# MoE routing phase: direct hi/lo split of the normalised activations, gather regrouped by feature half, softmax and window copies rescheduled

A Trainium2 kernel in Tile, reviewed for correctness before it was run.

## The reference

~~~python
import jax, jax.numpy as jnp
from jax import lax
import numpy as np
D_MODEL = 1024
BATCH = 1
SEQ = 256
DEPTH = 2
D_CONV = D_MODEL // 2
D_POOL = D_MODEL // 2
CONV_K = 31
POOL_WINDOWS = (2, 4, 8, 16)
N_POOL_GROUPS = len(POOL_WINDOWS)
POOL_GROUP = D_POOL // N_POOL_GROUPS
POOL_OUT_GROUP = D_MODEL // N_POOL_GROUPS
N_BRANCHES = 2
D_IN = 2 * D_CONV + D_POOL + N_BRANCHES * D_MODEL
N_EXPERT_GROUPS = 4
EXPERTS_PER_GROUP = 8
N_EXPERTS = N_EXPERT_GROUPS * EXPERTS_PER_GROUP
TOP_K = 2
D_EXPERT = D_MODEL // 4
N_MOD = 6
EPS = 1e-6
kernel_name = "hybrid_conformer_pool_hmoe_adaln"
def rms_norm(x, g):
    xf = x.astype(jnp.float32)
    y = xf * lax.rsqrt(jnp.mean(xf * xf, axis=-1, keepdims=True) + EPS)
    return (y * g.astype(jnp.float32)).astype(x.dtype)
def layer_norm(x, g, b):
    xf = x.astype(jnp.float32)
    mu = jnp.mean(xf, axis=-1, keepdims=True)
    var = jnp.mean(jnp.square(xf - mu), axis=-1, keepdims=True)
    y = (xf - mu) * lax.rsqrt(var + EPS)
    return (y * g.astype(jnp.float32) + b.astype(jnp.float32)).astype(x.dtype)
def modulate(h, shift, scale):
    return h * (1 + scale[:, None, :]) + shift[:, None, :]
def conformer_conv_branch(u, conv_w, conv_b, ln_g, ln_b, w_pw, b_pw):
    a, g = jnp.split(u, 2, axis=-1)
    v = a * jax.nn.sigmoid(g)
    v = lax.conv_general_dilated(
        v, conv_w[:, None, :], window_strides=(1,), padding=[(CONV_K - 1, 0)],
        dimension_numbers=("NWC", "WIO", "NWC"), feature_group_count=D_CONV) + conv_b
    v = jax.nn.silu(layer_norm(v, ln_g, ln_b))
    return v @ w_pw + b_pw
def causal_window_mean(u, w):
    s_len = u.shape[1]
    cs = jnp.cumsum(u.astype(jnp.float32), axis=1)
    shifted = jnp.pad(cs, ((0, 0), (w, 0), (0, 0)))[:, :s_len]
    count = jnp.minimum(jnp.arange(1, s_len + 1), w).astype(jnp.float32)
    return ((cs - shifted) / count[None, :, None]).astype(u.dtype)
def pool_branch(u, pool_w, pool_scale):
    b, s, _ = u.shape
    ug = u.reshape(b, s, N_POOL_GROUPS, POOL_GROUP)
    pooled = jnp.stack([causal_window_mean(ug[:, :, gi], w)
                        for gi, w in enumerate(POOL_WINDOWS)], axis=2) - ug
    y = jnp.einsum("bsgc,gco->bsgo", pooled, pool_w).reshape(b, s, D_MODEL)
    return y * pool_scale
def hierarchical_moe(h, w_rg, b_rg, w_re, b_re, w_g, w_u, w_d):
    b, s, d = h.shape
    t = h.reshape(b * s, d)
    n_tok = t.shape[0]
    group_probs = jax.nn.softmax((t @ w_rg + b_rg).astype(jnp.float32), axis=-1)
    p_group, g_idx = lax.top_k(group_probs, 1)
    exp_logits = (t @ w_re + b_re).astype(jnp.float32).reshape(n_tok, N_EXPERT_GROUPS, EXPERTS_PER_GROUP)
    in_group = jnp.take_along_axis(exp_logits, g_idx[:, :, None], axis=1)[:, 0]
    p_exp, e_idx = lax.top_k(jax.nn.softmax(in_group, axis=-1), TOP_K)
    weights = p_group * p_exp / jnp.sum(p_exp, axis=-1, keepdims=True)
    expert_id = g_idx * EXPERTS_PER_GROUP + e_idx
    combine = jnp.sum(jax.nn.one_hot(expert_id, N_EXPERTS, dtype=jnp.float32) * weights[..., None],
                      axis=1).astype(h.dtype)
    out = jnp.zeros_like(t)
    for gi in range(N_EXPERT_GROUPS):
        sl = slice(gi * EXPERTS_PER_GROUP, (gi + 1) * EXPERTS_PER_GROUP)
        act = jax.nn.silu(jnp.einsum("td,edh->teh", t, w_g[sl])) * jnp.einsum("td,edh->teh", t, w_u[sl])
        out = out + jnp.einsum("teh,ehd->td", act * combine[:, sl, None], w_d[sl])
    return out.reshape(b, s, d)
def setup_inputs(seed: int = 0) -> dict:
    key = jax.random.key(seed)
    ks = jax.random.split(key, 24)
    f32 = jnp.float32
    nrm = lambda k, shape, scale: (jax.random.normal(k, shape, f32) * scale)
    return {
        "x": nrm(ks[0], (BATCH, SEQ, D_MODEL), 1.0),
        "c": nrm(ks[1], (BATCH, D_MODEL), 1.0),
        "mixer_norm_g": 1.0 + nrm(ks[2], (DEPTH, D_MODEL), 0.05),
        "w_ada": nrm(ks[3], (DEPTH, D_MODEL, N_MOD * D_MODEL), 0.5 * D_MODEL ** -0.5),
        "b_ada": nrm(ks[4], (DEPTH, N_MOD * D_MODEL), 0.02),
        "w_in": nrm(ks[5], (DEPTH, D_MODEL, D_IN), D_MODEL ** -0.5),
        "conv_w": nrm(ks[6], (DEPTH, CONV_K, D_CONV), CONV_K ** -0.5),
        "conv_b": nrm(ks[7], (DEPTH, D_CONV), 0.02),
        "conv_ln_g": 1.0 + nrm(ks[8], (DEPTH, D_CONV), 0.05),
        "conv_ln_b": nrm(ks[9], (DEPTH, D_CONV), 0.02),
        "w_conv_out": nrm(ks[10], (DEPTH, D_CONV, D_MODEL), D_CONV ** -0.5),
        "b_conv_out": nrm(ks[11], (DEPTH, D_MODEL), 0.02),
        "pool_w": nrm(ks[12], (DEPTH, N_POOL_GROUPS, POOL_GROUP, POOL_OUT_GROUP), POOL_GROUP ** -0.5),
        "pool_scale": 1.0 + nrm(ks[13], (DEPTH, D_MODEL), 0.1),
        "w_out": nrm(ks[14], (DEPTH, D_MODEL, D_MODEL), D_MODEL ** -0.5),
        "ffn_norm_g": 1.0 + nrm(ks[15], (DEPTH, D_MODEL), 0.05),
        "w_router_group": nrm(ks[16], (DEPTH, D_MODEL, N_EXPERT_GROUPS), D_MODEL ** -0.5),
        "b_router_group": nrm(ks[17], (DEPTH, N_EXPERT_GROUPS), 0.01),
        "w_router_expert": nrm(ks[18], (DEPTH, D_MODEL, N_EXPERTS), D_MODEL ** -0.5),
        "b_router_expert": nrm(ks[19], (DEPTH, N_EXPERTS), 0.01),
        "w_expert_gate": nrm(ks[20], (DEPTH, N_EXPERTS, D_MODEL, D_EXPERT), D_MODEL ** -0.5),
        "w_expert_up": nrm(ks[21], (DEPTH, N_EXPERTS, D_MODEL, D_EXPERT), D_MODEL ** -0.5),
        "w_expert_down": nrm(ks[22], (DEPTH, N_EXPERTS, D_EXPERT, D_MODEL), D_EXPERT ** -0.5),
        "final_norm_g": 1.0 + nrm(ks[23], (D_MODEL,), 0.05),
    }
def reference(x, c, mixer_norm_g, w_ada, b_ada, w_in, conv_w, conv_b, conv_ln_g, conv_ln_b,
              w_conv_out, b_conv_out, pool_w, pool_scale, w_out, ffn_norm_g,
              w_router_group, b_router_group, w_router_expert, b_router_expert,
              w_expert_gate, w_expert_up, w_expert_down, final_norm_g):
    c_act = jax.nn.silu(c)
    for l in range(DEPTH):
        mod = c_act @ w_ada[l] + b_ada[l]
        sh1, sc1, g1, sh2, sc2, g2 = jnp.split(mod, N_MOD, axis=-1)
        h = modulate(rms_norm(x, mixer_norm_g[l]), sh1, sc1)
        proj = h @ w_in[l]
        u_conv = proj[..., :2 * D_CONV]
        u_pool = proj[..., 2 * D_CONV:2 * D_CONV + D_POOL]
        gate_a, gate_b = jnp.split(jax.nn.sigmoid(proj[..., 2 * D_CONV + D_POOL:]), N_BRANCHES, axis=-1)
        y_a = conformer_conv_branch(u_conv, conv_w[l], conv_b[l], conv_ln_g[l], conv_ln_b[l],
                                    w_conv_out[l], b_conv_out[l])
        y_b = pool_branch(u_pool, pool_w[l], pool_scale[l])
        mixed = gate_a * y_a + gate_b * y_b
        x = x + g1[:, None, :] * (mixed @ w_out[l])
        h2 = modulate(rms_norm(x, ffn_norm_g[l]), sh2, sc2)
        x = x + g2[:, None, :] * hierarchical_moe(h2, w_router_group[l], b_router_group[l],
                                                  w_router_expert[l], b_router_expert[l],
                                                  w_expert_gate[l], w_expert_up[l], w_expert_down[l])
    return rms_norm(x, final_norm_g)
_drawn_inputs = setup_inputs
def setup_inputs(seed=0):
    import zlib
    import numpy as np
    out = dict(_drawn_inputs(seed))
    spreads = {}
    factors = {'mixer_norm_g': 2.668,
     'conv_b': 5.169,
     'conv_ln_g': 3.905,
     'conv_ln_b': 7.336,
     'b_conv_out': 6.111,
     'b_router_group': 25.222,
     'b_router_expert': 19.291}
    for name, (base, spread) in spreads.items():
        noise = np.random.default_rng([zlib.crc32(name.encode()), seed]).standard_normal(out[name].shape)
        drawn = base * np.exp(spread * noise) if base else spread * noise
        out[name] = __import__('jax').numpy.asarray(drawn.astype(out[name].dtype))
    for name, factor in factors.items():
        out[name] = (out[name] * factor).astype(out[name].dtype)
    return out
~~~

## The kernel before

This version passed the check below.

Parts that the change does not touch are left out, as marked.

~~~python
from contextlib import ExitStack
import concourse.bass as bass
import concourse.tile as tile
from concourse import mybir
from concourse._compat import with_exitstack
F32 = mybir.dt.float32
F32R = mybir.dt.float32r
BF = mybir.dt.bfloat16
I32 = mybir.dt.int32
U32 = mybir.dt.uint32
AF = mybir.ActivationFunctionType
OP = mybir.AluOpType
AX = mybir.AxisListType
E = mybir.EngineType
PSUM = bass.MemoryType.PSUM
P = 128
D = 1024
KC = D // P
SEQ = 256
TT = SEQ // P
DEPTH = 2
DCONV = 512
CONV_K = 31
WINDOWS = (2, 4, 8, 16)
NG = 4
EPG = 8
NE = NG * EPG
DE = 256
EPS = 1e-6
CAP = 64
SPC = 256
NCHUNK = SEQ * 2 // SPC
LAST = SEQ * 2 - CAP
RING = 14
SPARE = {"X0": ("mixers", 84), "wh": ("mixers", 84), "hT": ("mixers", 24), "bigA": ("routed", 84), "bigB": ("routed", 84)}
RC = 8 + NE
BIG = 3.0e38
LEAD = 2
START = {0: ((0, 0), 0, 1, 4, 2, 5, 3, 6, 7, (0, 1), (1, 0), (1, 1)),
         1: ((0, 0), (0, 1), 0, 1, 4, 2, 5, 3, 6, 7, (1, 0), (1, 1))}
DIV_DVE = {0, 1, 2, 3}
FILL = (12, 24)
TAPS1, TAPS2 = 7, 6
ON_DVE = {2, 4, 6, 8, 30, 32, 34, 35, 36, 38}
@with_exitstack
def trunk(ctx, tc, x, c, mixer_norm_g, w_ada, b_ada, w_in, conv_w, conv_b, conv_ln_g, conv_ln_b,
# ... lines 47 to 50 left out
    cst = ctx.enter_context(tc.tile_pool(name="cst", bufs=1))
    ring = ctx.enter_context(tc.tile_pool(name="ring", bufs=RING))
    work = ctx.enter_context(tc.tile_pool(name="work", bufs=1))
    two = ctx.enter_context(tc.tile_pool(name="two", bufs=2))
    psA = ctx.enter_context(tc.tile_pool(name="psA", bufs=2, space=PSUM))
    psB = ctx.enter_context(tc.tile_pool(name="psB", bufs=2, space=PSUM))
    psT = ctx.enter_context(tc.tile_pool(name="psT", bufs=1, space=PSUM))
    psD = ctx.enter_context(tc.tile_pool(name="psD", bufs=3, space=PSUM))
    def pa(shape):
        return psA.tile(shape, F32, name="pa", tag="pa")
    def pb(shape):
        return psB.tile(shape, F32, name="pb", tag="pb")
    def pt(shape):
        return psT.tile(shape, F32, name="pt", tag="pt")
    def pd(shape):
        return psD.tile(shape, F32, name="pd", tag="pd")
# ... lines 67 to 79 left out
    def room(key, q):
        if sum(k not in finished for k in held) < RING:
            held[key] = 1
            return ring.tile([P, 2048], F32, name="wt", tag="wt")
        if q is not None:
            for tag, (when, last) in SPARE.items():
                if state[when] >= key[1] and q < last and spare.get(tag) in (None, *finished):
                    spare[tag] = key
                    return work.tile([P, 2048], F32, name="wx", tag=tag)
# ... lines 89 to 167 left out
    cT = cst.tile([P, KC], F32, name="cT")
    nc.scalar.dma_start(out=cT, in_=c[0].rearrange("(p k) -> p k", k=KC))
    xs = cst.tile([P, TT, D], F32, name="xs")
    for tt in range(TT):
        nc.scalar.dma_start(out=xs[:, tt, :], in_=x[0, tt * P:(tt + 1) * P, :])
    idc = cst.tile([P, P + 4], F32, name="idc")
    ident = idc[:, 2:P + 2]
    ones = cst.tile([P, P], F32, name="ones")
    tri = cst.tile([P, P], BF, name="tri")
    onesb = cst.tile([P, P], BF, name="onesb")
    Q = cst.tile([P, 2, P], F32, name="Q")
    jmp = work.tile([P, P], I32, name="jmp", tag="xn")
# ... lines 180 to 187 left out
    io64 = cst.tile([P, NE], F32, name="io64")
    ioq = cst.tile([P, NE // 2, 2], F32, name="ioq")
    iob = cst.tile([P, NE // 2], F32, name="iob")
    iog = cst.tile([P, NG, EPG], F32, name="iog")
    io32 = cst.tile([P, NE], F32, name="io32")
    io256 = cst.tile([P, SPC], F32, name="io256")
# ... lines 194 to 200 left out
    mhalf = cst.tile([P, 2], F32, name="mhalf")
    nc.vector.memset(mhalf, -0.5)
    deps = cst.tile([P, 1], F32, name="deps")
    nc.vector.memset(deps, EPS)
    rc16 = cst.tile([P, 4, 16], F32, name="rc16")
    io16 = cst.tile([P, 16], F32, name="io16")
# ... lines 207 to 211 left out
    cact = cst.tile([P, KC], F32, name="cact")
    cb = cst.tile([P, KC, 32], F32, name="cb")
    nc.scalar.activation(cact, cT, AF.Silu)
    nc.vector.tensor_copy(cb, cact[:, :, None].to_broadcast([P, KC, 32]))
    L = [{} for _ in range(DEPTH)]
    def small_ada(l):
        s = L[l]
        s["bcol"] = cst.tile([P, 6, KC], F32, name=f"bcol{l}")
        small.append((s["bcol"], b_ada[l].rearrange("(m p k) -> p m k", p=P, k=KC)))
        for nm, v in (("mg", mixer_norm_g), ("fg", ffn_norm_g)):
            s[nm] = cst.tile([P, KC], F32, name=f"{nm}{l}")
            small.append((s[nm], v[l].rearrange("(p k) -> p k", k=KC)))
        for nm in ("A1", "B1", "A2", "B2"):
            s[nm] = cst.tile([P, KC], F32, name=f"{nm}{l}")
    def small_mix(l):
        s = L[l]
        rt = work.tile([P, 2 * P + D], F32, name="rows", tag="hT")
# ... lines 229 to 239 left out
        s["wr"] = wr = work.tile([P, KC, RC], F32, name="wr")
# ... lines 241 to 243 left out
        s["br"] = work.tile([P, RC], F32, name="br")
# ... lines 245 to 248 left out
    def vec_cols(l):
# ... lines 250 to 253 left out
        col = work.tile([P, 152], F32, name="cols")
# ... lines 255 to 271 left out
    def ada_gen(l, m):
# ... lines 273 to 284 left out
        part = two.tile([P, 512], F32, name="part", bufs=3)
# ... lines 286 to 291 left out
        def fin():
            if row:
                s["g1" if m == 2 else "g2"] = g = work.tile([P, D], F32, name="gb")
# ... lines 295 to 310 left out
        pending.append((m, fin))
    def square(tt, h, dst, ss):
        hs = slice(h * 512, (h + 1) * 512)
        nc.scalar.activation(dst[:, hs], xs[:, tt, hs], AF.Square, scale=float(D) ** -0.5, accum_out=ss[:, h:h + 1])
    def rms_scale(tt, ss):
        sm = two.tile([P, 1], F32, name="sm")
        nc.vector.scalar_tensor_tensor(sm, ss[:, 0:1], ss[:, 1:2], deps, op0=OP.add, op1=OP.add)
        rs = two.tile([P, 1], F32, name="rs", bufs=4)
# ... lines 319 to 324 left out
    def mixer(l, mix, norm, g1):
        s = L[l]
        xn, rss = norm
        hT = [work.tile([P, KC, SEQ], F32R, name="hhl", tag=t) for t in ("bigA", "bigB")]
# ... lines 329 to 337 left out
        def modulate(kp):
            if kp % 2 == 0:
                st["ft"] = (mix, work)[kp // 2].tile([P, 4, SEQ], F32, name="hf", tag=("acc", "t1")[kp // 2])
            f = st["f", kp] = st["ft"][:, 2 * (kp % 2):2 * (kp % 2) + 2, :]
            for kk in range(2):
# ... lines 343 to 346 left out
                else:
                    nc.vector.tensor_scalar(f[:, kk, :], hps[kp][:, kk, :], s["A1"][:, k:k + 1], s["B1"][:, k:k + 1],
                                            op0=OP.mult, op1=OP.add)
        def divide(kp):
            f = st["f", kp]
            ks = slice(2 * kp, 2 * kp + 2)
# ... lines 353 to 355 left out
        vpad = work.tile([P, 4, 30 + SEQ], F32, name="vpad")
        upad = work.tile([P, 4, 16 + SEQ], F32, name="upad", tag="gb")
# ... lines 358 to 361 left out
        bufs = [tuple(work.tile([P, 2, 1024], F32R, name=nm, tag=tag) for nm, tag in pair)
                for pair in ((("whi0", "wh"), ("wlo0", "wl0")), (("whi1", "xn"), ("wlo1", "wl1")))]
        sp = {}
        def do_split(n, hf):
# ... lines 366 to 369 left out
            if n == 19 and hf == 0:
                bufs.append(tuple(work.tile([P, 2, 1024], F32R, name=nm, tag=tag)
# ... lines 372 to 436 left out
        def pool_sum(i):
            if i == 0:
                st["pw"] = work.tile([P, 7, n16], F32, name="pw", tag="hT")
# ... lines 440 to 443 left out
        def pool_mean(i):
            if i == 0:
                st["pooled"] = work.tile([P, 4, SEQ], F32, name="pooled", tag="t1")
# ... lines 447 to 452 left out
        def pool_out(m2):
            pw = tiles["pw", l]
            p = (pt if m2 % 2 else pd)([P, 2, SEQ])
            for q in range(2):
                nc.tensor.matmul(p[:, q, :], pw[:, m2, q * P:(q + 1) * P], st["pooled"][:, m2, :],
# ... lines 458 to 462 left out
        def total(src):
            t = two.tile([P, 2, SEQ], F32, name="lt", tag="part", bufs=3)
            nc.vector.tensor_tensor(t, src[:, :2, :], src[:, 2:, :], op=OP.add)
            nc.vector.tensor_tensor(t[:, 0, :], t[:, 0, :], t[:, 1, :], op=OP.add)
            return t[:, 0, :]
        def ln_a():
            t = total(acc)
            pm = pd([P, SEQ])
            nc.tensor.matmul(pm, ones, t, start=True, stop=True)
            nc.vector.scalar_tensor_tensor(acc, pm[:, None, :].to_broadcast([P, 4, SEQ]), -1.0 / DCONV, acc,
                                           op0=OP.mult, op1=OP.add)
            sq = work.tile([P, 4, SEQ], F32, name="sq", tag="vpad")
            nc.scalar.activation(sq, acc, AF.Square)
            st["sq"] = total(sq)
        def ln_b():
# ... lines 478 to 481 left out
            ve = two.tile([P, TT], F32, name="ve")
            nc.vector.tensor_scalar(ve, pv, 1.0 / DCONV, EPS, op0=OP.mult, op1=OP.add)
            rs = two.tile([P, TT], F32, name="rs2")
            nc.gpsimd.tensor_tensor(rs, ve, mhalf, op=OP.pow)
            rb = work.tile([P, TT, P], F32, name="rb", tag="vpad")
            for tt in range(TT):
                nc.vector.tensor_scalar(rb[:, tt, :], ones, rs[:, tt:tt + 1], None, op0=OP.mult)
            st["rb"] = rb
        def ln_c():
            pr = pd([P, SEQ])
            for tt in range(TT):
                nc.tensor.matmul(pr[:, tt * P:(tt + 1) * P], st["rb"][:, tt, :], ident, start=True, stop=True)
            nc.vector.tensor_tensor(acc, acc, pr[:, None, :].to_broadcast([P, 4, SEQ]), op=OP.mult)
            ah = work.tile([P, 4, SEQ], F32R, name="ah", tag="vpad")
            al = work.tile([P, 4, SEQ], F32R, name="al", tag="t1")
            for j in range(4):
                nc.scalar.activation(acc[:, j, :], acc[:, j, :], AF.Silu, bias=s["lb"][:, j:j + 1],
                                     scale=s["lg"][:, j:j + 1])
                nc.scalar.copy(ah[:, j, :], acc[:, j, :])
                nc.vector.tensor_tensor(al[:, j, :], acc[:, j, :], ah[:, j, :].bitcast(F32), op=OP.subtract)
            st["ah"], st["al"] = ah, al
        lates = (z for a in late[l] for z in ada_gen(*a))
        with tc.manual_schedule(engines={E.PE, E.DVE, E.Activation, E.Pool}):
# ... lines 505 to 512 left out
            sg = work.tile([P, 4, SEQ], F32, name="sg", tag="t1")
            acc = mix.tile([P, 4, SEQ], F32, name="acc")
            for n in range(14):
                if n == 6:
                    st["mixed"] = work.tile([P, 8, SEQ], F32, name="mixed", tag="X0")
                if n == 11:
                    st["ga"] = work.tile([P, 8, SEQ], F32, name="ga", tag="hT")
                for hf in range(2):
                    mms(n, hf, ln_b if (n, hf) == (13, 1) else None)
                    if n == 0 and hf == 1:
                        vec_cols(l)
                    if n == 13:
# ... lines 525 to 532 left out
                    conv(2 * n + hf)
                    if hf == 0 and 7 <= n <= 10:
                        pool_mean(n - 7)
                    do_split(n + 2, hf)
                    if hf == 0 and 6 <= n <= 9:
                        pool_sum(n - 6)
                    if (n, hf) == (10, 1):
# ... lines 540 to 545 left out
                if n == 0:
                    for _ in g1:
                        pass
                if n == 7 and l + 1 < DEPTH:
                    small_ada(l + 1)
            for _ in lates:
                pass
            mhl = [work.tile([P, 8, SEQ], F32R, name="mhl", tag=t) for t in ("bigA", "bigB")]
            ah, al = st["ah"], st["al"]
            cps = [(pa if q % 2 == 0 else pb)([P, 2, SEQ]) for q in range(4)]
            mt4 = mix.tile([P, 4, SEQ], F32, name="mt4", tag="acc")
            def mixed_a(m2):
                for q in (2 * m2, 2 * m2 + 1):
                    t = mt4[:, q % 4, :]
                    nc.vector.scalar_tensor_tensor(t, cps[q // 2][:, q % 2, :], s["bo"][:, q:q + 1], st["ga"][:, q, :],
                                                   op0=OP.add, op1=OP.mult)
                    nc.gpsimd.tensor_tensor(t, st["mixed"][:, q, :], t, op=OP.add)
            def mixed_b(m2):
                for q in (2 * m2, 2 * m2 + 1):
                    t = mt4[:, q % 4, :]
                    nc.scalar.copy(mhl[0][:, q, :], t)
                    nc.vector.tensor_tensor(mhl[1][:, q, :], t, mhl[0][:, q, :].bitcast(F32), op=OP.subtract)
            for i in range(2):
                for m in range(8):
                    hi, lo = sp[14 + i, m // 4]
                    ms = slice(m % 4 * P, (m % 4 + 1) * P)
                    for jj in range(2):
                        j = 2 * i + jj
                        mm3(cps[m // 2][:, m % 2, :], hi[:, jj, ms], lo[:, jj, ms], ah[:, j, :], al[:, j, :],
                            j == 0 and m % 2 == 0, j == 3)
                    if i == 1 and m % 2:
                        mixed_a(m // 2)
                        if m > 1:
# ... lines 579 to 581 left out
                if i == 0:
                    flush()
            ps = [[pd([P, 512]), pd([P, 512])], [pd([P, 512]), pt([P, 512])]]
            def out_mm(i, tt, hs=range(2)):
                ts = slice(tt * P, (tt + 1) * P)
                for h in hs:
                    hi, lo = sp[16 + i, h]
                    for mm in range(2):
                        m = 2 * i + mm
                        mm3(ps[tt][h], mhl[0][:, m, ts], mhl[1][:, m, ts], hi[:, mm, :], lo[:, mm, :], m == 0, m == 7)
            def out_add(tt, hs=range(2)):
                for h in hs:
                    hs = slice(h * 512, (h + 1) * 512)
                    t = two.tile([P, 512], F32, name="ot", tag="part", bufs=3)
                    nc.vector.tensor_tensor(t, ps[tt][h], s["g1"][:, hs], op=OP.mult)
                    nc.vector.tensor_tensor(xs[:, tt, hs], xs[:, tt, hs], t, op=OP.add)
            for i in range(2):
                for tt in range(TT):
# ... lines 600 to 606 left out
            router_prep(l)
        return out_mm, out_add
    def router_prep(l):
        s = L[l]
        b2 = work.tile([P, KC, RC], F32, name="b2", tag="t1")
        nc.vector.tensor_tensor(b2, s["wr"], s["B2"][:, :, None].to_broadcast([P, KC, RC]), op=OP.mult)
        b2s = two.tile([P, RC], F32, name="b2s", bufs=1)
        nc.vector.tensor_reduce(out=b2s, in_=b2.rearrange("p k e -> p e k"), axis=AX.X, op=OP.add)
        p = pd([P, RC])
        nc.tensor.matmul(p, ones, b2s, start=True, stop=True)
        s["lb2"] = work.tile([P, RC], F32, name="lb2")
        nc.vector.tensor_tensor(s["lb2"], p, s["br"], op=OP.add)
        nc.vector.tensor_tensor(s["wr"], s["wr"], s["A2"][:, :, None].to_broadcast([P, KC, RC]), op=OP.mult)
    def route(l, moe, out_mm, out_add):
        s = L[l]
        xT = work.tile([P, KC, SEQ], F32, name="xT", tag="wl1")
        xhl = [work.tile([P, TT, D], F32R, name="xhl", tag=t) for t in ("bigA", "bigB")]
        scr = work.tile([P, TT, D], F32, name="scr", tag="xn")
        rtile = work.tile([P, 4 * (30 + SEQ)], F32, name="rtile", tag="vpad")
        rtop = [0]
        def rt(name, shape, dt=F32):
# ... lines 628 to 633 left out
            if dt != F32:
                v = v.bitcast(dt)
            return v.rearrange(*{2: ("p a -> p a",), 3: ("p (a b) -> p a b",), 4: ("p (a b c) -> p a b c",)}[len(shape)],
                               **dict(zip("abc"[:len(shape) - 2], shape[1:-1])))
        lg = rt("lg", [P, TT, RC])
# ... lines 639 to 646 left out
        O = rt("O", [P, TT, 2, NE])
# ... lines 648 to 654 left out
        so = rt("so", [P, NE])
        si = rt("si", [P, NE], I32)
        G2 = work.tile([P, 2, TT, SPC], F32R, name="G2", tag="t1")
        rss = []
        gens = [ada_gen(*a) for a in post[l]]
        def fill(n):
            while n and gens:
                if next(gens[0], 0) == 0:
                    gens.pop(0)
                else:
                    n -= 1
        sss = [two.tile([P, 2], F32, name="ss") for _ in range(TT)]
        tps, rps = {}, {}
        def trans(tt):
            v = xs[:, tt, :].rearrange("p (m k) -> p k m", k=KC)
            tps[tt] = [pa([P, 4, P]), pb([P, 4, P])]
            for h in range(2):
                for kk in range(4):
                    nc.tensor.transpose(tps[tt][h][:, kk, :], v[:, 4 * h + kk, :], ident)
        def evac(tt):
            ts = slice(tt * P, (tt + 1) * P)
            nc.scalar.copy(xT[:, :4, ts], tps[tt][0])
            nc.vector.tensor_copy(xT[:, 4:, ts], tps[tt][1])
        def xn_hi(tt, a):
            if a:
                nc.scalar.copy(xhl[0][:, tt, :], scr[:, tt, :])
            else:
                nc.scalar.activation(scr[:, tt, :].rearrange("p (k m) -> p k m", k=KC),
                                     xs[:, tt, :].rearrange("p (m k) -> p k m", k=KC), AF.Identity, scale=rss[tt])
        def xn_lo(tt, h):
            hs = slice(h * 512, (h + 1) * 512)
            nc.gpsimd.tensor_tensor(xhl[1][:, tt, hs], scr[:, tt, hs], xhl[0][:, tt, hs].bitcast(F32), op=OP.subtract)
        def router(tt):
            p = rps[tt] = pa([P, RC])
            for k in range(KC):
                nc.tensor.matmul(p, xT[:, k, tt * P:(tt + 1) * P], s["wr"][:, k, :], start=k == 0, stop=k == KC - 1)
        def topk_a(tt):
            p = rps[tt]
            nc.vector.scalar_tensor_tensor(lg[:, tt, :], p, rss[tt], s["lb2"], op0=OP.mult, op1=OP.add)
            nc.vector.max(out=gm[:, tt, :], in_=lg[:, tt, :EPG])
            nc.vector.max_index(out=gx[:, tt, :], in_max=gm[:, tt, :], in_values=lg[:, tt, :EPG])
            nc.vector.tensor_copy(gi[:, tt:tt + 1], gx[:, tt, 0:1])
            nc.vector.tensor_scalar(pen[:, tt, :], iog.rearrange("p g e -> p (g e)"), gi[:, tt:tt + 1], -BIG,
                                    op0=OP.not_equal, op1=OP.mult)
        def topk_b(tt):
            nc.vector.tensor_tensor(lm[:, tt, :], lg[:, tt, EPG:], pen[:, tt, :], op=OP.add)
            nc.vector.max(out=em[:, tt, :], in_=lm[:, tt, :])
# ... lines 702 to 708 left out
        def count():
            p = r["rp"] = pb([P, 4, NE])
            mm = []
            for tt in range(TT):
# ... lines 713 to 717 left out
            for i, (q, a, b) in enumerate(mm):
                nc.tensor.matmul(p[:, q, :], a, b, start=i == 0, stop=i == len(mm) - 1, skip_group_check=True)
        def pick(dst, src):
            nc.vector.tensor_tensor(po, O, src[:, :, None, :].to_broadcast([P, TT, 2, NE]), op=OP.mult)
            nc.vector.tensor_reduce(out=dst, in_=po, axis=AX.X, op=OP.add)
        def place():
            pick(pk, r["rp"][:, :TT, :])
            for ch in range(NCHUNK):
                if ch:
                    nc.vector.tensor_scalar(pk, pk, float(-SPC), None, op0=OP.add)
                for tt in range(TT):
                    onehot(G2[:, ch], tt, pk[:, tt, :])
        def windows():
            nc.vector.tensor_scalar(so, r["rp"][:, 2, :], float(LAST), None, op0=OP.min)
            nc.vector.tensor_copy(si, so)
            cm = rt("cm", [P, 1])
            nc.vector.tensor_reduce(out=cm, in_=r["rp"][:, 3, :], axis=AX.X, op=OP.max)
            r["fl"] = rt("fl", [P, 1], I32)
            nc.vector.tensor_scalar(r["fl"], cm, float(CAP), None, op0=OP.is_gt)
        def codes():
            lim = pen[:, 0, :]
            nc.vector.tensor_scalar(lim, r["rp"][:, 2, :], float(CAP), None, op0=OP.add)
            nc.vector.tensor_tensor(ov, r["rp"][:, :TT, :], lim[:, None, :].to_broadcast([P, TT, NE]), op=OP.is_ge)
            nc.vector.scalar_tensor_tensor(px, ov, 4096.0, r["rp"][:, :TT, :], op0=OP.mult, op1=OP.add)
            nc.vector.tensor_tensor(px, px, so[:, None, :].to_broadcast([P, TT, NE]), op=OP.subtract)
            for i, t in enumerate((io64, ioq.rearrange("p a b -> p (a b)"))):
                cd = pen if i else lm
                nc.vector.tensor_tensor(cd, px, t[:, None, :].to_broadcast([P, TT, NE]), op=OP.add)
                pick(code[:, i], cd)
        XTp = [work.tile([P, KC // 2, NCHUNK * SPC], F32, name="XTp", tag=f"wl{h}") for h in range(2)]
        def gather(ch):
            for kp in range(KC // 2):
                p = ((pa, pa, pd, pd), (pb, pd, pa, pa))[ch][kp]([P, 2, SPC])
                for kk in range(2):
                    k = 2 * kp + kk
                    for tt in range(TT):
                        for q in range(2):
                            nc.tensor.matmul(p[:, kk, :], xhl[q][:, tt, k * P:(k + 1) * P], G2[:, ch, tt, :],
                                             start=kk + tt + q == 0, stop=tt + q == 2, skip_group_check=True)
                for kk in range(2):
                    k = 2 * kp + kk
                    dst = XTp[k // 4][:, k % 4, ch * SPC:(ch + 1) * SPC]
                    if kp % 2:
                        nc.scalar.activation(dst, p[:, kk, :], AF.Identity, bias=s["B2"][:, k:k + 1],
                                             scale=s["A2"][:, k:k + 1])
                    else:
                        nc.vector.tensor_scalar(dst, p[:, kk, :], s["A2"][:, k:k + 1], s["B2"][:, k:k + 1],
                                                op0=OP.mult, op1=OP.add)
        r = dict(XTp=XTp, rss=rss, lg=lg, lm=lm, gm=gm, em=em, O=O, ov=ov, po=po, code=code, si=si, rt=rt, fill=fill)
        out_mm(2, 0)
        out_mm(3, 0)
        out_add(0)
        out_mm(2, 1)
        for h in range(2):
            square(0, h, scr[:, 0, :], sss[0])
        trans(0)
        rss.append(rms_scale(0, sss[0]))
        evac(0)
        xn_hi(0, 0)
        out_mm(3, 1, [0])
        out_add(1, [0])
        router(0)
        topk_a(0)
        square(1, 0, scr[:, 1, :], sss[1])
        out_mm(3, 1, [1])
        state["mixers"] = l
        issue()
        s["brow"] = work.tile([P, D], F32, name="brow", tag="ra")
        for z in (0, 64):
            nc.gpsimd.dma_start(out=s["brow"][z:z + 1, :], in_=b_ada[l:l + 1, 5 * D:6 * D])
        out_add(1, [1])
        topk_b(0)
        xn_hi(0, 1)
        xn_lo(0, 0)
        square(1, 1, scr[:, 1, :], sss[1])
        rss.append(rms_scale(1, sss[1]))
        xn_lo(0, 1)
        fill(6)
        trans(1)
        evac(1)
        xn_hi(1, 0)
        xn_hi(1, 1)
        xn_lo(1, 0)
        xn_lo(1, 1)
        fill(3)
        router(1)
        topk_a(1)
        topk_b(1)
        fill(FILL[0])
        count()
        place()
        fill(FILL[1])
        windows()
        gather(0)
        softmax(l, r)
        gather(1)
        state["routed"] = l
        issue()
        codes()
        return r
        return r
    def onehot(G, tt, sl):
        nc.vector.tensor_scalar(G[:, tt, :], io256, sl[:, 0:1], None, op0=OP.is_equal)
        nc.vector.scalar_tensor_tensor(G[:, tt, :], io256, sl[:, 1:2], G[:, tt, :].bitcast(F32),
                                       op0=OP.is_equal, op1=OP.add)
    def softmax(l, r):
        rt, O, lg, gm, lm, em = (r[k] for k in ("rt", "O", "lg", "gm", "lm", "em"))
        ge = rt("ge", [P, TT, NG])
        nc.vector.tensor_tensor(ge, lg[:, :, :NG], gm[:, :, 0:1].to_broadcast([P, TT, NG]), op=OP.subtract)
        em2 = rt("em2", [P, TT, NE])
        nc.vector.tensor_tensor(em2, lm, em[:, :, 0:1].to_broadcast([P, TT, NE]), op=OP.subtract)
        pe = rt("pe", [P, TT, 2])
        nc.vector.tensor_tensor(pe, em[:, :, 0:2], em[:, :, 0:1].to_broadcast([P, TT, 2]), op=OP.subtract)
        for t in (ge, em2, pe):
            nc.scalar.activation(t, t, AF.Exp)
# ... lines 833 to 855 left out
    def spread(r):
        code = r["code"]
        rq = two.tile([P, TT, 2, P], F32, name="rq", tag="part", bufs=3)
        dg = two.tile([P, TT, 2, P], F32, name="dg", tag="part", bufs=3)
        for tt in range(TT):
            for i in range(2):
                nc.vector.tensor_scalar(rq[:, tt, i, :], io256[:, :P], code[:, 1, tt, i:i + 1], None, op0=OP.is_equal)
                nc.vector.tensor_scalar(dg[:, tt, i, :], ident, code[:, 0, tt, i:i + 1], None, op0=OP.mult)
        pw = pd([P, NE // 2])
        for n in range(4):
            nc.tensor.matmul(pw, rq[:, n // 2, n % 2, :], r["wb"][:, n // 2, n % 2, :], start=n == 0, stop=n == 3)
        pu = pd([P, TT, 2, P])
        for tt in range(TT):
            nc.tensor.matmul(pu[:, tt], ones, dg[:, tt].rearrange("p a c -> p (a c)"), start=tt == 0, stop=tt == TT - 1,
# ... lines 870 to 872 left out
        r["ur"] = work.tile([P, 2, TT, P], F32, name="ur")
        nc.scalar.copy(r["ur"], pu.rearrange("p t i c -> p i t c"))
    def overflow(l, r, moe):
        s = L[l]
        eng = [E.PE, E.Activation, E.DVE, E.Pool]
        flag = nc.values_load(r["fl"][0:1, 0:1], engines=eng, min_val=0, max_val=1)
        with tc.If(flag > 0):
            xo = work.tile([P, 2, D], F32, name="xo", tag="xn")
# ... lines 881 to 886 left out
            for tt in range(TT):
                nc.scalar.activation(xn, xs[:, tt, :].rearrange("p (m k) -> p k m", k=KC), AF.Identity,
                                     scale=r["rss"][tt])
                for h in range(2):
                    p = pa([P, 4, P])
                    for kk in range(4):
                        nc.tensor.transpose(p[:, kk, :], xn[:, 4 * h + kk, :], ident)
# ... lines 894 to 897 left out
                for e in range(NE):
                    p = pa([P, 2, DE])
                    for i, wsrc in enumerate((w_expert_gate, w_expert_up)):
                        wv = wsrc[l, e].rearrange("(p k) h -> p k h", k=KC)
                        for h in range(2):
                            w = wsp.rearrange("p (k h) -> p k h", h=DE)
                            nc.gpsimd.dma_start(out=w, in_=wv[:, 4 * h:4 * h + 4, :])
                            for kk in range(4):
                                k = 4 * h + kk
                                nc.tensor.matmul(p[:, i, :], hT[:, k, :], w[:, kk, :], start=k == 0, stop=k == KC - 1)
                    sl = moe.tile([P, DE], F32, name="sl")
# ... lines 909 to 914 left out
                    aT = moe.tile([P, 2, P], F32, name="aT")
                    nc.vector.tensor_copy(aT, q)
                    o = [pd([P, 512]) for _ in range(2)]
                    for h in range(2):
                        nc.gpsimd.dma_start(out=wsp, in_=w_expert_down[l, e].rearrange("(j p) n -> p j n", p=P)[:, h])
                        for n in range(2):
                            nc.tensor.matmul(o[n], aT[:, h, :], wsp[:, n * 512:(n + 1) * 512], start=h == 0, stop=h == 1)
                    for n in range(2):
                        ns = slice(n * 512, (n + 1) * 512)
                        t = two.tile([P, 512], F32, name="ot", tag="part", bufs=3)
                        nc.vector.tensor_tensor(t, o[n], s["g2"][:, ns], op=OP.mult)
                        nc.vector.tensor_tensor(xs[:, tt, ns], xs[:, tt, ns], t, op=OP.add)
    def experts(l, r, moe):
        s = L[l]
        nb = NE // 2
        GTs, ys = {}, {}
        XTW = r["XTW"] = [work.tile([P, KC, 2 * CAP], F32, name="XTW", tag=t) for t in ("t1", "ra")]
        def window(b):
            if b >= nb:
                return
            for j in range(2):
                e = 2 * b + j
                v = nc.values_load(r["si"][0:1, e:e + 1], engines=[E.Activation], min_val=0, max_val=LAST)
                for h in range(2):
                    nc.scalar.copy(XTW[b % 2][:, 4 * h:4 * h + 4, CAP * j:CAP * j + CAP],
                                   r["XTp"][h][:, :, bass.ds(v, CAP)])
        def prep(b):
            if b >= nb:
                return
            g = GTs[b] = moe.tile([P, TT, P], F32R, name="GT", bufs=2)
            u = r["ur"]
            nc.vector.tensor_scalar(g, u[:, 0], iob[:, b:b + 1], None, op0=OP.is_equal)
            nc.vector.scalar_tensor_tensor(g, u[:, 1], iob[:, b:b + 1], g.bitcast(F32), op0=OP.is_equal, op1=OP.add)
        def scatter(b, part):
            if b < 0:
                return
            h, tt = divmod(part, 2)
            hs = slice(h * 512, (h + 1) * 512)
            o = outs[part] = (pa if b == nb - 2 and part > 1 else pd)([P, 512])
            nc.tensor.matmul(o, GTs[b][:, tt, :], ys[b][0][:, hs], start=True, stop=False)
            nc.tensor.matmul(o, GTs[b][:, tt, :], ys[b][1][:, hs], start=False, stop=True)
        def add(b, part):
            if b < 0:
                return
            h, tt = divmod(part, 2)
            hs = slice(h * 512, (h + 1) * 512)
            nc.vector.tensor_tensor(xs[:, tt, hs], xs[:, tt, hs], outs.pop(part), op=OP.add)
        def down(b, n):
            wd = need(*(("ed", l, 2 * b + j) for j in range(2)))
            ns = slice(n * 512, (n + 1) * 512)
            if b < nb - 1:
                wv = [w[:, :, ns] for w in wd]
            else:
                wv = [wd[n][:, j] for j in range(2)]
            o = pd([P, 512])
            for h in range(2):
                for j in range(2):
# ... lines 972 to 974 left out
        def gain(b, n):
            y = downs["y", n] = two.tile([P, 512], F32, name="y", tag="part", bufs=3)
            nc.vector.tensor_tensor(y, downs.pop(n), s["g2"][:, n * 512:(n + 1) * 512], op=OP.mult)
            nc.scalar.copy(ys[b][0][:, n * 512:(n + 1) * 512], y)
        def rest(b, n):
            yh, yl = (v[:, n * 512:(n + 1) * 512] for v in ys[b])
            nc.vector.tensor_tensor(yl, downs.pop(("y", n)), yh.bitcast(F32), op=OP.subtract)
        outs, downs = {}, {}
        aTs = {}
        def blocks():
          with tc.manual_schedule(engines={E.PE}):
            for b in range(nb):
                p = pb([P, 2, DE])
                XT = XTW[b % 2]
                for h in range(2):
# ... lines 990 to 997 left out
                if b == 0:
                    spread(r)
                    prep(0)
                window(b + 1)
                sl = moe.tile([P, DE], F32, name="sl", bufs=1)
                nc.scalar.activation(sl, p[:, 0, :], AF.Silu)
# ... lines 1004 to 1009 left out
                aTs[b] = moe.tile([P, 2, P], F32, name="aT", bufs=1)
# ... lines 1011 to 1018 left out
                yhl = work.tile([P, 2, D], F32R, name="yhl", tag="xn")
# ... lines 1020 to 1026 left out
                for j in range(2):
                    done(("ed", l, 2 * b + j))
                if b == 5 and l + 1 < DEPTH:
                    small_mix(l + 1)
                if l + 1 == DEPTH and b in (5, 9):
                    final_gain(b)
          with tc.manual_schedule(engines={E.PE, E.DVE, E.Activation, E.Pool}):
            b = nb - 1
            xn = work.tile([P, TT, D], F32, name="xn", tag="X0")
            sss = [two.tile([P, 2], F32, name="ss") for _ in range(TT)]
            rss = []
            for n in range(2):
                down(b, n)
# ... lines 1040 to 1053 left out
            for tt in range(TT):
                if l + 1 == DEPTH:
                    nc.gpsimd.tensor_tensor(xn[:, tt, :512], xs[:, tt, :512], fin_g["b"][:, :512], op=OP.mult)
                square(tt, 1, xn[:, tt, :], sss[tt])
            for tt in range(TT):
                rss.append(rms_scale(tt, sss[tt]))
            if l + 1 == DEPTH:
                finish(xn, rss)
          return xn, rss
        window(0)
        weights(l, r)
        r["fill"](100)
        flush()
        overflow(l, r, moe)
        return blocks
    fin_g = {}
    def final_gain(b):
        if b == 5:
            fz = work.tile([P, 2, D], F32, name="fz", tag="hT")
            fin_g["row"], fin_g["b"] = fz[:, 0, :], fz[:, 1, :]
            nc.gpsimd.memset(fin_g["row"], 0.0)
            nc.scalar.dma_start(out=fin_g["row"][0:1, :], in_=final_norm_g.rearrange("(a n) -> a n", a=1))
        else:
            for h in range(2):
                p = pd([P, 512])
                nc.tensor.matmul(p, Q[:, 0, :], fin_g["row"][:, h * 512:(h + 1) * 512], start=True, stop=True)
                nc.scalar.copy(fin_g["b"][:, h * 512:(h + 1) * 512], p)
    def finish(xn, rss):
        h0, h1 = slice(0, 512), slice(512, 1024)
        for tt in range(TT):
            nc.scalar.activation(xn[:, tt, h0], xn[:, tt, h0], AF.Identity, scale=rss[tt])
            nc.vector.scalar_tensor_tensor(xn[:, tt, h1], xs[:, tt, h1], rss[tt], fin_g["b"][:, h1],
                                           op0=OP.mult, op1=OP.mult)
            for hs in (h0, h1):
                nc.sync.dma_start(out=out[0, tt * P:(tt + 1) * P, hs], in_=xn[:, tt, hs])
    small_ada(0)
    small_mix(0)
    issue()
    xn = work.tile([P, TT, D], F32, name="xn", tag="X0")
    rss = []
    for tt in range(TT):
        ss = two.tile([P, 2], F32, name="ss")
        for h in range(2):
            square(tt, h, xn[:, tt, :], ss)
        rss.append(rms_scale(tt, ss))
    norm = xn, rss
    for l in range(DEPTH):
        for a in pre[l]:
# ... lines 1102 to 1107 left out
        with tc.tile_pool(name=f"mix{l}", bufs=1) as mix:
            outs = mixer(l, mix, norm, g1)
        with tc.tile_pool(name=f"moe{l}", bufs=1) as moe:
            with tc.manual_schedule(engines={E.PE, E.DVE, E.Activation, E.Pool}):
                r = route(l, moe, *outs)
                blocks = experts(l, r, moe)
            norm = blocks()
_INS = ['x', 'c', 'mixer_norm_g', 'w_ada', 'b_ada', 'w_in', 'conv_w', 'conv_b', 'conv_ln_g', 'conv_ln_b',
# ... lines 1116 to 1118 left out
_OUTS = [((1, SEQ, D), 'float32')]
def kernel(**inputs):
# ... lines 1121 to 1125 left out
    for name in _INS:
        a = _np.ascontiguousarray(inputs[name])
        arrays[f"in_{name}_dram"] = a
        args.append(nc.dram_tensor(f"in_{name}_dram", a.shape, mybir.dt.from_np(a.dtype), kind="ExternalInput").ap())
    for i, (shape, dtype) in enumerate(_OUTS):
        dt = mybir.dt.from_np(_np.dtype(dtype))
        args.append(nc.dram_tensor(f"out_{i}_dram", shape, dt, kind="ExternalOutput").ap())
    with tile.TileContext(nc) as tc:
        trunk(tc, *args)
    r = _run(nc, [arrays], core_ids=[0])
    return r.results[0]["out_0_dram"]
~~~

## The change

The change shortens the path from router to experts. The normalised activations are written straight into the F32R high and low parts from `xs` and the row scale, without the pass through `scr`, and the low part moves from Pool to DVE. `gather` now walks feature halves, so that each `XTp[h]` is complete as early as possible, and `window` copies half by half with its offset registers kept in `regs`. The combine-weight softmax is not needed until `weights`, so it moves off the gather path to just after `window(0)`.

~~~diff
--- before.py
+++ after.py
@@ -674,17 +674,22 @@
         def evac(tt):
             ts = slice(tt * P, (tt + 1) * P)
             nc.scalar.copy(xT[:, :4, ts], tps[tt][0])
             nc.vector.tensor_copy(xT[:, 4:, ts], tps[tt][1])
-        def xn_hi(tt, a):
-            if a:
-                nc.scalar.copy(xhl[0][:, tt, :], scr[:, tt, :])
+        def split(tt, h):
+            hs = slice(4 * h, 4 * h + 4)
+            x = xs[:, tt, :].rearrange("p (m k) -> p k m", k=KC)[:, hs]
+            hi, lo = (t[:, tt, :].rearrange("p (k m) -> p k m", k=KC)[:, hs] for t in xhl)
+            return x, hi, lo
+        def xn_hi(tt, h):
+            x, hi, _ = split(tt, h)
+            if tt and h:
+                nc.vector.tensor_scalar(hi, x, rss[tt], None, op0=OP.mult)
             else:
-                nc.scalar.activation(scr[:, tt, :].rearrange("p (k m) -> p k m", k=KC),
-                                     xs[:, tt, :].rearrange("p (m k) -> p k m", k=KC), AF.Identity, scale=rss[tt])
+                nc.scalar.activation(hi, x, AF.Identity, scale=rss[tt])
         def xn_lo(tt, h):
-            hs = slice(h * 512, (h + 1) * 512)
-            nc.gpsimd.tensor_tensor(xhl[1][:, tt, hs], scr[:, tt, hs], xhl[0][:, tt, hs].bitcast(F32), op=OP.subtract)
+            x, hi, lo = split(tt, h)
+            nc.vector.scalar_tensor_tensor(lo, x, rss[tt], hi.bitcast(F32), op0=OP.mult, op1=OP.subtract)
         def router(tt):
             p = rps[tt] = pa([P, RC])
             for k in range(KC):
                 nc.tensor.matmul(p, xT[:, k, tt * P:(tt + 1) * P], s["wr"][:, k, :], start=k == 0, stop=k == KC - 1)
@@ -744,20 +749,21 @@
                 cd = pen if i else lm
                 nc.vector.tensor_tensor(cd, px, t[:, None, :].to_broadcast([P, TT, NE]), op=OP.add)
                 pick(code[:, i], cd)
         XTp = [work.tile([P, KC // 2, NCHUNK * SPC], F32, name="XTp", tag=f"wl{h}") for h in range(2)]
-        def gather(ch):
-            for kp in range(KC // 2):
-                p = ((pa, pa, pd, pd), (pb, pd, pa, pa))[ch][kp]([P, 2, SPC])
+        def gather(h):
+            for z in range(4):
+                kp, ch = 2 * h + z % 2, z // 2
+                p = ((pa, pa, pd, pb), (pd, pd, pa, pa))[h][z]([P, 2, SPC])
                 for kk in range(2):
                     k = 2 * kp + kk
                     for tt in range(TT):
                         for q in range(2):
                             nc.tensor.matmul(p[:, kk, :], xhl[q][:, tt, k * P:(k + 1) * P], G2[:, ch, tt, :],
                                              start=kk + tt + q == 0, stop=tt + q == 2, skip_group_check=True)
                 for kk in range(2):
                     k = 2 * kp + kk
-                    dst = XTp[k // 4][:, k % 4, ch * SPC:(ch + 1) * SPC]
+                    dst = XTp[h][:, k % 4, ch * SPC:(ch + 1) * SPC]
                     if kp % 2:
                         nc.scalar.activation(dst, p[:, kk, :], AF.Identity, bias=s["B2"][:, k:k + 1],
                                              scale=s["A2"][:, k:k + 1])
                     else:
@@ -773,8 +779,9 @@
         trans(0)
         rss.append(rms_scale(0, sss[0]))
         evac(0)
         xn_hi(0, 0)
+        xn_hi(0, 1)
         out_mm(3, 1, [0])
         out_add(1, [0])
         router(0)
         topk_a(0)
@@ -785,10 +792,8 @@
         s["brow"] = work.tile([P, D], F32, name="brow", tag="ra")
         for z in (0, 64):
             nc.gpsimd.dma_start(out=s["brow"][z:z + 1, :], in_=b_ada[l:l + 1, 5 * D:6 * D])
         out_add(1, [1])
-        topk_b(0)
-        xn_hi(0, 1)
         xn_lo(0, 0)
         square(1, 1, scr[:, 1, :], sss[1])
         rss.append(rms_scale(1, sss[1]))
         xn_lo(0, 1)
@@ -796,21 +801,21 @@
         trans(1)
         evac(1)
         xn_hi(1, 0)
         xn_hi(1, 1)
-        xn_lo(1, 0)
-        xn_lo(1, 1)
+        topk_b(0)
         fill(3)
         router(1)
         topk_a(1)
         topk_b(1)
+        xn_lo(1, 0)
         fill(FILL[0])
         count()
         place()
         fill(FILL[1])
+        xn_lo(1, 1)
         windows()
         gather(0)
-        softmax(l, r)
         gather(1)
         state["routed"] = l
         issue()
         codes()
@@ -928,17 +933,19 @@
         s = L[l]
         nb = NE // 2
         GTs, ys = {}, {}
         XTW = r["XTW"] = [work.tile([P, KC, 2 * CAP], F32, name="XTW", tag=t) for t in ("t1", "ra")]
-        def window(b):
+        regs = {}
+        def window(b, hs=range(2)):
             if b >= nb:
                 return
-            for j in range(2):
-                e = 2 * b + j
-                v = nc.values_load(r["si"][0:1, e:e + 1], engines=[E.Activation], min_val=0, max_val=LAST)
-                for h in range(2):
+            for h in hs:
+                for j in range(2):
+                    e = 2 * b + j
+                    if h == hs[0]:
+                        regs[e] = nc.values_load(r["si"][0:1, e:e + 1], engines=[E.Activation], min_val=0, max_val=LAST)
                     nc.scalar.copy(XTW[b % 2][:, 4 * h:4 * h + 4, CAP * j:CAP * j + CAP],
-                                   r["XTp"][h][:, :, bass.ds(v, CAP)])
+                                   r["XTp"][h][:, :, bass.ds(regs[e], CAP)])
         def prep(b):
             if b >= nb:
                 return
             g = GTs[b] = moe.tile([P, TT, P], F32R, name="GT", bufs=2)
@@ -1060,8 +1067,9 @@
             if l + 1 == DEPTH:
                 finish(xn, rss)
           return xn, rss
         window(0)
+        softmax(l, r)
         weights(l, r)
         r["fill"](100)
         flush()
         overflow(l, r, moe)
~~~

## The check

The check is the build for the chip, then a run in the instruction-level simulator with its race detector on. The run must end, and the outputs must be finite and agree with the reference within bounds. The ways it can end:

A. it passes
B. a data race: two accesses to the same memory (SBUF, PSUM or DRAM) that nothing orders, a PSUM bank conflict among them
C. a semaphore race: a wait that different increments can meet, or an increment or clear that is not ordered with a wait and can change what the wait sees
D. deadlock or hang: instructions wait on each other for ever, whether the build finds the cycle, the simulator stops, or the run times out
E. NaN or inf turns up in an output or on the way
F. wrong values: finite, but they differ from the reference by more than the check allows
G. a read of memory that was never written or still holds another tile's data, or an access out of bounds
H. the build refuses the kernel: no space, an operand or instruction that the hardware rules do not allow, or a check of the builder such as low-precision accumulation
I. the chip stops the program with an error

## The review, before the run

**Split.** `x`, `hi` and `lo` are all [P, 4, 128]: `xs` viewed as `(m k) -> k m`, `xhl` as `(k m) -> k m`, both sliced `4h:4h+4`. `xn_lo` computes `x*rss - hi`, the same remainder as before. Both parts are written as F32R. Safe.

**Slots bigA and bigB.** `xn_hi(0, 0)` now writes `xhl[0]` instead of `scr`, ahead of `out_mm(3, 1, [0])` and `out_mm(3, 1, [1])`, which still read `mhl[0]` in the same slot. ACT must therefore wait for PE to finish those matmuls.
- PE needs only `evac(0)` for `router(0)`, and ACT issues its part of that before `xn_hi`.
- DVE's `out_add(1, [0])` and `topk_a(0)` need nothing later from ACT.
- With order kept per engine this is a stall and not a cycle. It would be a cycle only if the manual schedule fixed one order across engines.
- `xhl[1]` is first written by `xn_lo(0, 0)`, after all the `out_mm` calls.

**Gather.** `kp = 2*h + z%2`, `ch = z//2` visits all eight (kp, ch) pairs once. `k // 4 == h`, so `XTp[h][:, k % 4]` is right.
- Each `p` is 2×256 fp32, one bank. The single `start` clears the bank's bits and the kk=1 half overwrites first, as the Trainium skill's "PSUM — Partial Sum Buffer" describes.
- `rp` holds one of two pb slots until `codes`. The gather takes only one pb, as before. The pa and pd tiles are evacuated in order.
- Both halves of `xn_lo(1, ·)` precede `gather(0)`.

**Window.** With `hs=range(2)`, `regs[e]` is loaded at h=0 and reused at h=1. Offsets stay within `LAST` = 448 and 448+64 = 512. Safe.

**topk_b(0) later.** It still follows `topk_a(0)` and precedes `count`, and its visible operands are indexed by tt. Safe.

**Softmax moved: the place that deserves the least trust.** Its inputs are `lg, gm, lm, em`. It used to run between the gathers, before `codes()`. It now runs in `experts`, after `route` has returned, and so after `codes()`.
- `codes` uses `lm` as scratch: `cd = pen if i else lm`, then `nc.vector.tensor_tensor(cd, px, t..., op=OP.add)`. At i=0 this overwrites the masked expert logits with `px + io64`.
- The softmax then computes `em2 = lm - em[:, :, 0:1]` and `nc.scalar.activation(t, t, AF.Exp)` on it. Tile orders the write before the read faithfully. There is no race; the data is simply the wrong data.
- `px` is the position of a token in an expert's window, plus 4096 on overflow. The fill of `io64` is not shown, but the name and the match against `iob` point to 64·e.
- `lm` then holds about 64e+pos, up to about 2000 at e=31, while `em[..., 0]` still holds an ordinary top logit of a few units.
- Before the change every argument was ≤ 0, with masked entries near -3e38. Now e=2 already gives about 128 minus a few, above the fp32 exp limit near 88.7. Every token's row contains +inf.
- The Trainium skill's "ScalarE: Activation LUTs" notes that exp overflows far positive, so nothing clamps it.
- The lines that consume `em2` are not shown. If its sum is the softmax denominator, `pe` becomes 0 and the top-2 normalisation becomes 0/0, so NaN reaches `wb`, the rows and `xs`. Finite but wrong weights would need a formula in which the infinity vanishes.

`lg`, `gm` and `em` are not overwritten, so the group probability and `pe` are intact. Only `em2` is damaged. The repair is to take `em2` before `codes`, or to give `codes` its own scratch.

Chances: A 4%, B 1%, C 1%, D 9%, E 72%, F 9%, G 1%, H 2%, I 1%.

Forecast: E

## The result

The version produced NaN or inf.

~~~text
NonfiniteError: dt.float32@rtile_1681_set+812:[[1144, 128], [1, 64]]_acted has 7680 nonfinite elements, 93.75%
~~~

## The repair

A later version passed the same check. Against the failing version:

~~~diff
--- before.py
+++ after.py
@@ -740,19 +740,19 @@
             r["fl"] = rt("fl", [P, 1], I32)
             nc.vector.tensor_scalar(r["fl"], cm, float(CAP), None, op0=OP.is_gt)
         def codes():
             lim = pen[:, 0, :]
             nc.vector.tensor_scalar(lim, r["rp"][:, 2, :], float(CAP), None, op0=OP.add)
             nc.vector.tensor_tensor(ov, r["rp"][:, :TT, :], lim[:, None, :].to_broadcast([P, TT, NE]), op=OP.is_ge)
             nc.vector.scalar_tensor_tensor(px, ov, 4096.0, r["rp"][:, :TT, :], op0=OP.mult, op1=OP.add)
             nc.vector.tensor_tensor(px, px, so[:, None, :].to_broadcast([P, TT, NE]), op=OP.subtract)
             for i, t in enumerate((io64, ioq.rearrange("p a b -> p (a b)"))):
-                cd = pen if i else lm
+                cd = pen
                 nc.vector.tensor_tensor(cd, px, t[:, None, :].to_broadcast([P, TT, NE]), op=OP.add)
                 pick(code[:, i], cd)
         XTp = [work.tile([P, KC // 2, NCHUNK * SPC], F32, name="XTp", tag=f"wl{h}") for h in range(2)]
         def gather(h):
             for z in range(4):
                 kp, ch = 2 * h + z % 2, z // 2
                 p = ((pa, pa, pd, pb), (pd, pd, pa, pa))[h][z]([P, 2, SPC])
                 for kk in range(2):
                     k = 2 * kp + kk
~~~

## Why

**The lines.** The diff deletes `softmax(l, r)` from between the two gathers. It puts it in `experts`, after `window(0)`. `route` ends with `codes()` before it returns `r`, and `experts` is called after that, so the softmax now follows `codes`.

`codes` uses the masked expert logits as scratch. In `cd = pen if i else lm` the first pass (i = 0, the `io64` table) chooses `lm`. Then `nc.vector.tensor_tensor(cd, px, t[:, None, :]..., op=OP.add)` writes `px + io64` over it. That was harmless while the softmax ran first, because nothing printed needed `lm` afterwards.

**The arithmetic.** The softmax forms `em2` as `lm` minus `em[:, :, 0:1]` and applies `AF.Exp`. While `lm` held the logits, `em[..., 0]` was the maximum of that row, from `nc.vector.max(out=em[:, tt, :], in_=lm[:, tt, :])`. Every argument was therefore at most 0. After `codes`, `lm` holds window codes, while `em` still holds the old logits.

The fill of `io64` is among the lines left out. The use of the code, as a slot number compared with `iob` per block of two experts with `CAP` = 64, points to 64·e plus the position. On that reading e = 2 starts at 128. Subtracting an ordinary top logit leaves it above the fp32 limit for exp, near 88.7. Experts 0 and 1 start at 0 and 64 and can stay below it.

**The message.** The access `[[1144, 128], [1, 64]]` has the row length of `rtile`, 4 × (30 + 256) = 1144. It covers 64 elements per partition. Of the three tiles given to `AF.Exp`, `ge` has 2 × 4 = 8 elements, `pe` has 2 × 2 = 4 and `em2` has 2 × 32 = 64, so the tile is `em2`.

The count 7680 of 8192 is 128 × 60. That averages 30 of 32 experts over the 256 tokens, which fits e = 2 to 31 overflowing and e = 0 and 1 staying finite. The run stopped at this activation. No race was reported, since the softmax read exactly what the code had put there before it.

**The repair.** Its single changed line, `cd = pen`, sends both passes of the loop to `pen`, so `lm` keeps the logits until the softmax reads them. `pen` is free by then:
- its penalty values were consumed in `topk_b`;
- `lim = pen[:, 0, :]` was consumed by the `ov` line just above;
- the first code is reduced by `pick(code[:, 0], cd)` before the second pass overwrites it;
- `pen` is not in the dictionary `r`, so the softmax cannot reach it through `r`.

This removes the cause and does not merely silence the check. The later softmax position stays, and the run passes with it. The rewritten split, the regrouped gather and the cached window registers are untouched by the repair and had no part in the failure.

**Not settled.** The message gives only a total, so which experts overflowed is inferred from the count. It does not say which layer's routing stopped. The lines that consume `em2` are left out, so what the infinities would have become downstream is not shown. Moving the softmax back ahead of `codes()` in the failing version should also work; not run.

## On a chip

Yes, it would do harm there too: the program order itself puts slot codes where the logits should be, so a chip would compute the exponential of the wrong numbers. The Trainium skill's "ScalarE: Activation LUTs" says exp overflows far positive, so large arguments would not come out as sensible weights. How the damage would spread rests on lines not shown.

## The review in hindsight

The review named the cause and the right letter. The deciding step was to compare the call order before and after the move, then search what now runs in between for writes to the softmax inputs: "`codes` uses `lm` as scratch". It also put a number on it, "already" at e = 2 about 128 against 88.7, and the run's average of 30 of 32 experts per token fits that threshold.

One hedge was unnecessary. The review made NaN depend on unseen lines: "If its sum is the softmax denominator". The letter covers inf on the way, and the activation on `em2` alone was enough; the run stopped there, before any sum. The weight left on wrong values could have been smaller for the same reason.

## What to carry to other kernels

When a call is moved later in a schedule, list its inputs and look for writes to them in everything it now follows, above all tiles reused as scratch under another name, as in `cd = pen if i else lm`. Automatic dependency tracking orders such a write before the read and reports no race, so the fault has to be found in the order of the code or in the values. For an exponential, check that the maximum subtracted still belongs to the data it is subtracted from. The count of nonfinite elements can then suggest how many entries per row overflowed; it does not name them.
